# A change to a kernel

A Trainium2 kernel in raw Bass. Each change is traced through the code before it is run; then its result is given, and at the end why.

## The inputs

From the reference program:

~~~python
D_MODEL = 1024
BATCH = 1
SEQ = 512
DEPTH = 2
D_RNN = 1024
RNN_BLOCKS = 16
RNN_BLOCK = D_RNN // RNN_BLOCKS
CONV_WIDTH = 4
LRU_C = 8.0
N_HEADS = 16
QK_NOPE = 64
QK_ROPE = 32
V_HEAD = 64
Q_LORA = 384
KV_LORA = 256
ROPE_THETA = 10000.0
Q_BLOCK = 128
D_MIX = N_HEADS * V_HEAD
IN_WIDTH = 2 * D_RNN + Q_LORA + KV_LORA + QK_ROPE + 2 * D_MIX
D_FF = 3 * D_MODEL
FFN_CONV_WIDTH = 3
ALPHA = (2 * DEPTH) ** 0.25
BETA = (8 * DEPTH) ** -0.25
EPS = 1e-6
NEG_INF = -1e30
HY_WIDTH = D_MODEL // 4
HY_GROUPS = 4
ATT_WIDTH = D_MODEL // 2
ATT_HEADS = 4
ATT_HEAD_DIM = ATT_WIDTH // (2 * ATT_HEADS)
POOL_WINDOWS = (2, 4, 8, 16)
POOL_WIDTH = D_MODEL - HY_WIDTH - ATT_WIDTH
POOL_GROUP = POOL_WIDTH // len(POOL_WINDOWS)
IN_WIDTH_2 = 3 * HY_WIDTH + 3 * ATT_WIDTH + POOL_WIDTH
ROPE_THETA_2 = 500000.0
ROPE_DIM = ATT_HEAD_DIM // 4
HY_EMB = 33
HY_BANDS = (HY_EMB - 1) // 2
HY_FILTER_HIDDEN = 64
HY_DECAY_TARGET = 1e-2
HY_FAST_DECAY = 0.3
HY_SLOW_DECAY = 1.5
HY_SHIFT = 0.0
def setup_inputs(seed=0):
    out = dict(first_inputs(seed))
    for name, value in second_inputs(seed + 1).items():
        if name != "x":
            out[name + "_2"] = value
    return out
def setup_inputs(seed=0):
    import zlib
    import numpy as np
    out = dict(_drawn_inputs(seed))
    spreads = {}
    factors = {'gx_b': 8.0,
     'ga_b': 27.099,
     'q_norm_g': 8.0,
     'kv_norm_g': 8.0,
     'ffn_conv_b': 3.672,
     'hy_conv_b_2': 3.948,
     'hy_fb1_2': 6.194,
     'hy_freq1_2': 5.392,
     'hy_fb2_2': 4.656,
     'hy_freq2_2': 5.101,
     'att_lq1_2': 7.924,
     'att_lk1_2': 5.522,
     'att_lk2_2': 11.13,
     'att_subln_g_2': 3.466,
     'pool_b_2': 7.706,
     'pool_scale_2': 4.454,
     'moe_bgc_2': 7.952,
     'moe_bgf_2': 25.298,
     'ple_bg_2': 26.165,
     'att_lq2_2': 4.401}
    for name, (base, spread) in spreads.items():
        noise = np.random.default_rng([zlib.crc32(name.encode()), seed]).standard_normal(out[name].shape)
        drawn = base * np.exp(spread * noise) if base else spread * noise
        out[name] = jnp.asarray(drawn.astype(out[name].dtype))
    for name, factor in factors.items():
        out[name] = (out[name] * factor).astype(out[name].dtype)
    return out
~~~

## The kernel

This version passes the check below. Parts that the changes do not touch are left out, as marked.

~~~python
from contextlib import ExitStack
import numpy as np
import concourse.bass as bass
from concourse import mybir
F32 = mybir.dt.float32
F32R = mybir.dt.float32r
I32 = mybir.dt.int32
ALU = mybir.AluOpType
ACT = mybir.ActivationFunctionType
AXX = mybir.AxisListType.X
ds = bass.ds
P = 128
S = 512
D = 1024
DEPTH = 2
HEAD = 1
C8 = D // P
ALPHA = float((2 * DEPTH) ** 0.25)
# ... lines 19 to 22 left out
FC = FF // P
SCALE1 = float((NOPE + ROPE) ** -0.5)
EPS1 = 1e-6
PAIRS = HEADS // 2
# ... lines 27 to 39 left out
DOWN_PER = FC // 8
U_OUT = U_ATT + ATT_UNITS
U_UP = U_OUT + OUT_UNITS
U_DOWN = U_UP + UP_UNITS
U1 = U_DOWN + DOWN_PER * C8
# ... lines 45 to 59 left out
    at, out = 0, {}
# ... lines 61 to 70 left out
        self.sem, self.n, self.off = sem, 0, 0
# ... lines 72 to 92 left out
    def at(self, name, kb, shape, dt=F32):
        size = int(np.prod(shape[1:])) * 4
        off = self.base + int(kb * 1024)
        assert off + size <= self.end, (name, off + size - self.end)
        return self.nc.alloc_sbuf_tensor_at(name, shape, dt, offset=off)
class Shared:
    def __init__(self, nc, mem, ps):
        self.ps = ps
        self.xh = mem.at("xh", 0, [P, C8, S], F32R)
        self.xl = mem.at("xl", 16, [P, C8, S], F32R)
        self.ring = mem.at("ring", 32, [P, RAW, 8 * P])
        self.wh = mem.at("wh", 48, [P, SPLIT, 8, P], F32R)
        self.wl = mem.at("wl", 56, [P, SPLIT, 8, P], F32R)
        self.z = mem.at("z", 64, [P, C8, S])
        self.par2 = mem.at("par2", 200, [P, NPAR2])
        self.ones_d = mem.at("ones_d", 207.25, [P, P])
        self.eps = mem.at("eps", 207.0625, [P, 4])
        self.tk = mem.at("tk_1", 207.125, [P, 6, 4])
# ... lines 111 to 114 left out
def split_unit(g, nc, sem, sh, slot, split_slot, n, apart=None):
# ... lines 116 to 120 left out
    nc.gpsimd.tensor_tensor(lo, raw, hi, ALU.subtract).then_inc(sem["w_split"], 1)
# ... lines 122 to 126 left out
            sp.wait_ge(sem["w_split"], u + 1)
# ... lines 128 to 132 left out
                sp.wait_ge(sem["w_split"], i * RAW + (u + j + 1))
# ... lines 134 to 139 left out
        g.wait_ge(sem["unit_done"], n + 1)
# ... lines 141 to 160 left out
def three(nc, out, wh, wl, xh, xl, first, last, **kw):
    nc.tensor.matmul(out, wh, xh, start=first, stop=False, **kw)
    nc.tensor.matmul(out, wh, xl, start=False, stop=False, **kw)
    return nc.tensor.matmul(out, wl, xh, start=False, stop=last, **kw)
def unit_products(pe, nc, sem, sh, xh, xl, bank, n, parity, first=True, last=True, ready=None, order=range(8), apart=None):
    pe.wait_ge(sem["w_split"], n + 1)
    wh, wl = apart or (sh.wh[:, parity, :, :], sh.wl[:, parity, :, :])
    for k in order:
        if ready is not None and k in ready:
            pe.wait_ge(sem[ready[k][0]], ready[k][1])
        mm = three(nc, bank, wh[:, k, :], wl[:, k, :], xh[:, k, :], xl[:, k, :],
# ... lines 172 to 186 stand in the diff
    return at
def shifted_norm(nc, sem, sh, r, z0, x0, t0, ident, ones_c, ones_d, eps, eps_copy, gain, shift, sqb, sqa, za, tk, of_x):
    ps, z, xh, xl = sh.ps, sh.z, sh.xh, sh.xl
# ... lines 190 to 192 left out
    delta, square, var, std, rstd, part = (tk[:, n, :] for n in range(6))
    class Tensor:
        def first_mean(self, pe):
            pe.wait_ge(sem["z_ready"], z0 + 1)
# ... lines 197 to 209 left out
            pe.wait_ge(sem["z_ready"], z0 + C8)
# ... lines 211 to 236 left out
                V.scalar_tensor_tensor(z[:, m, :], z[:, m, :], ALPHA, bank, ALU.mult, ALU.add).then_inc(sem["z_ready"], 1)
            else:
                V.tensor_tensor(z[:, m, :], z[:, m, :], bank, ALU.add).then_inc(sem["z_ready"], 1)
            dve.wait_ge(sem["z_ready"], z0 + m + 1)
# ... lines 241 to 277 left out
    class Scalar:
# ... lines 279 to 283 left out
            nc.scalar.activation(eps_copy, eps, ACT.Sqrt).then_inc(sem["sqrt_there"], 1)
        def squares(self, act, m):
            if m < 2:
                act.wait_ge(sem["zs_ready"], 2 * r + m + 1)
            else:
                act.wait_ge(sem["z_ready"], z0 + m + 1)
                act.wait_ge(sem["sq_acc"], r * (C8 - 2) + (m - 2 if m > 2 else 1))
            nc.scalar.activation(sqb[:, m % 2, :], z[:, m, :], ACT.Square).then_inc(sem["sq_part"], 1)
        def root(self, act):
            act.wait_ge(sem["var_ready"], r + 1)
            nc.scalar.activation(std, var, ACT.Sqrt, bias=eps).then_inc(sem["std_there"], 1)
# ... lines 295 to 301 stand in the diff
            if m:
# ... lines 303 to 310 left out
                g.wait_ge(sem["xa_ready"], x0 + k + 1)
                nc.gpsimd.tensor_tensor(xl[:, k, :], z[:, k, :], xh[:, k, :], ALU.subtract).then_inc(sem["x_ready"], 1)
    return Tensor(), Vector(), Scalar(), Pool()
def entry_sums(nc, sem, sh, r, x0, ident, ones_d, bias, shift_b, eps, sqb, sqa, tk):
    ps, z = sh.ps, sh.z
# ... lines 316 to 326 left out
                pe.wait_ge(sem["xa_ready"], x0 + k + 1)
# ... lines 328 to 336 left out
    class Vector:
        def shift(self, dve, do):
            V = nc.vector
            dve.wait_ge(sem["bias_mm"], 1)
            do(V.reduce_sum(part[:, 0:1], ps_bias, AXX))
            do(V.tensor_scalar(shift_b, bias, part[:, 0:1], None, ALU.subtract))
# ... lines 343 to 357 left out
                act.wait_ge(sem["xa_ready"], x0 + k + 1)
# ... lines 359 to 365 left out
                                         ).then_inc(sem["xa_ready"], 1)
# ... lines 367 to 380 left out
def entry_norm(nc, sem, sh, ident, par, g0, b0, tk):
    ps, z, xh, xl = sh.ps, sh.z, sh.xh, sh.xl
# ... lines 383 to 386 left out
        mm.then_inc(sem["in_rstd"], 1)
    def vector(dve, do):
        V = nc.vector
        for k in range(2):
            do(V.tensor_tensor(z[:, k, :], z[:, k, :], ps_delta, ALU.subtract))
        dve.wait_ge(sem["in_rstd"], 1)
        for k in range(C8):
            V.tensor_tensor(z[:, k, :], z[:, k, :], ps_rstd, ALU.mult).then_inc(sem["in_rows"], 1)
            if k + 2 < C8:
                do(V.tensor_tensor(z[:, k + 2, :], z[:, k + 2, :], ps_delta, ALU.subtract))
    def scalar(act):
# ... lines 398 to 411 stand in the diff
def reduce_angle(dve, nc, step, r, ang, n):
# ... lines 413 to 418 left out
def first_block(nc, mem, sh, d_x, d_pos, d_cst, d_w, d_gw, d_par, d_par2):
    with ExitStack() as ctx:
        ps, xh, xl = sh.ps, sh.xh, sh.xl
        at = mem.at
        qt = at("qt", 64, [P, 2, S])
        rt = at("rt", 68, [P, 2, S])
# ... lines 425 to 452 left out
        cst, ones_d, eps, par2, tk, apart_next = sh.cst, sh.ones_d, sh.eps, sh.par2, sh.tk, sh.apart
# ... lines 454 to 460 left out
        ones_c = at("ones_c", 203.1875, [P, P])
# ... lines 462 to 468 stand in the diff
                 "kpe_sum", "kpe_ready", "dve_step", "ang_ready", "sin_ready", "abs_ready", "expl_ready", "lru_ready", "half_ready",
# ... lines 470 to 473 left out
        sem, sem_range = sems(nc, ctx, names)
# ... lines 475 to 478 left out
        def col(layer, name, k=0):
            return one(pars[layer], k + PAR1[name][0])
# ... lines 481 to 536 left out
                        sp.wait_ge(sem["x_ready"], at("x_ready", 0))
# ... lines 538 to 551 left out
                nc.gpsimd.memset(ones_d[:, :], 1.0 / D).then_inc(sem["consts"], 1)
                nc.gpsimd.memset(ones_c[:, :], 1.0 / P).then_inc(sem["consts"], 1)
                nc.gpsimd.memset(eps[:, 3:4], EPS1).then_inc(sem["consts"], 1)
                nc.gpsimd.memset(eps[:, 0:1], LN_EPS).then_inc(sem["consts"], 1)
                nc.gpsimd.memset(eps[:, 1:2], 1e-6).then_inc(sem["consts"], 1)
# ... lines 557 to 560 left out
                g.wait_ge(sem["w_split"], 1)
                nc.gpsimd.tensor_tensor(lo, raw, hi, ALU.subtract).then_inc(sem["w_split"], 1)
# ... lines 563 to 594 left out
                pe.sem_inc(sem["unit_done"], SPLIT)
# ... lines 596 to 598 left out
                        unit_products(pe, nc, sem, sh, xh, xl, bank, at("w_split", n), parity, **kw)
                    if layer:
                        two_units(pe, nc, sem, sh, xh, xl, (ps[:, 0, :], ps[:, 1, :]), layer * U1, 0, at("x_ready", -C8))
# ... lines 602 to 606 left out
                    pe.wait_ge(sem["consts"], 5)
# ... lines 608 to 626 left out
                        pe.wait_ge(sem["w_split"], at("w_split", n + 1))
# ... lines 628 to 637 left out
                            mm.then_inc(sem["unit_done" if t == 3 else "v_mm"], 1)
# ... lines 639 to 660 left out
                        mm.then_inc(sem["unit_done" if half else "q_mm"], 1)
# ... lines 662 to 669 left out
                            pe.wait_ge(sem["w_split"], at("w_split", n + 1))
# ... lines 671 to 674 left out
                            mm.then_inc(sem["unit_done"], 1)
# ... lines 676 to 710 left out
                        pe.wait_ge(sem["w_split"], at("w_split", n + 1))
# ... lines 712 to 725 left out
                    pe.wait_ge(sem["w_split"], at("w_split", U_QK0 + 1))
# ... lines 727 to 772 left out
                            pe.wait_ge(sem["z_ready"], at("z_ready", m - 3))
# ... lines 774 to 783 left out
                    two_units(pe, nc, sem, sh, xh, xl, (ps[:, 0, :], ps[:, 1, :]), at("w_split", U_UP), U_UP % 2, at("x_ready", 0))
# ... lines 785 to 792 left out
                            pe.wait_ge(sem["z_ready"], at("z_ready", C8 + m - 3))
# ... lines 794 to 816 left out
                act.wait_ge(sem["consts"], 5)
# ... lines 818 to 822 left out
                        act.wait_ge(sem["unit_done"], at("unit_done", SPLIT + u + 1))
# ... lines 824 to 855 left out
                        act.wait_ge(sem["unit_done"], at("unit_done", SPLIT + U_X + m + 1))
# ... lines 857 to 873 left out
                                act.wait_ge(sem["unit_done"], at("unit_done", SPLIT + U_V + c + 1))
# ... lines 875 to 882 left out
                        act.wait_ge(sem["unit_done"], at("unit_done", SPLIT + g_unit(m) + 1))
# ... lines 884 to 886 left out
                            act.wait_ge(sem["unit_done"], at("unit_done", SPLIT + qk_unit(h // 2) + 1))
# ... lines 888 to 926 left out
                        act.wait_ge(sem["unit_done"], at("unit_done", SPLIT + gate_unit(p, 0) + 1))
                        nc.scalar.activation(tb[:, :], ps[:, 6, :], ACT.Tanh, scale=0.5).then_inc(sem["gb_sig"], 1)
                        evac_pt(h + 1)
                        act.wait_ge(sem["unit_done"], at("unit_done", SPLIT + gate_unit(p, 1) + 1))
# ... lines 931 to 946 left out
                                act.wait_ge(sem["unit_done"], at("unit_done", SPLIT + f * 2 + (U_UP + half + 1)))
# ... lines 948 to 969 left out
                                        sh.wh[:, 0, :, :].rearrange("p a b -> p (a b)"), ALU.subtract).then_inc(sem["w_split"], 1)
# ... lines 971 to 1082 left out
                            dve.wait_ge(sem["unit_done"], at("unit_done", SPLIT + qk_unit(h // 2) + 1))
# ... lines 1084 to 1162 left out
                    def do(ins):
                        step.step(dve, ins)
# ... lines 1165 to 1169 left out
                            dve.wait_ge(sem["unit_done"], at("unit_done", SPLIT + u0 + (m + 1) * per_tile))
# ... lines 1171 to 1203 left out
EXPERTS, GROUPS, DE = 16, 4, 256
EC = DE // P
PLE = 256
NF = S // P
NG = NF // 2
TILES = EXPERTS + 7
# ... lines 1210 to 1216 stand in the diff
V_POOL = 0
# ... lines 1218 to 1226 left out
V_PLEG = V_OUT + C8
U2 = V_PLEG + C8
# ... lines 1229 to 1235 left out
RT, NRT = columns([("tri", P), ("iota", P), ("base", EXPERTS), ("over", EXPERTS), ("tile", TILES), ("tok", 8),
                   ("spare", TILES - EXPERTS), ("first", 4)])
TAB, NTAB = columns([("z", S), ("win", 4 * HW), ("trig", 2 * S), ("icnt", PC * S)])
PADW = 8
# ... lines 1240 to 1246 stand in the diff
        "pool_y": PC, "poolm_mm": PC, "pool_done": PC, "vt_mm": HYC, "vt_hi": HYC, "vt_ready": HYC, "dft_mm": 3 * NG, "even_out": NF,
        "spec_evac": 2 * NF, "ys_ready": NG, "hy_done": HYC, "lam_prod": 1, "lam_mm": 1, "lam_exp": 1, "s_mm2": 4 * AHEADS,
        "nmax2": 4 * AHEADS, "p_ready2": 8 * AHEADS, "a_ready2": 4 * AHEADS, "t_mm2": 4 * AHEADS, "at_ready": 4 * AHEADS,
# ... lines 1250 to 1264 stand in the diff
        pexp = at_("pexp", 64, [P, 2, 2, S])
# ... lines 1266 to 1287 left out
        pw = at_("pw", 180.5, [P, 2, S + 2 * PADW])
        spec = at_("spec", 172, [P, 8, S])
        ew = at_("ew", 80, [P, EW_BUFS, EW_UP + EW_DOWN])
        yg = at_("yg", 80, [P, 8, D])
# ... lines 1292 to 1311 left out
        sil = at_("sil", 152, [P, DE])
        hact = at_("hact", 153, [P, DE])
        hactT = at_("hactT", 154, [P, EC, P])
        xr = at_("xr", 156, [P, 4, D])
        xg = at_("xg", 156, [P, 2, D])
        ew_l = at_("ew_l", 80, [P, EW_BUFS, EW_UP + EW_DOWN], F32R)
        ew_h = at_("ew_h", 0, [P, HI_SLOTS, D], F32R)
        xgT_h = at_("xgT_h", 164, [P, C8, P], F32R)
        xgT_l = at_("xgT_l", 28, [P, C8, P], F32R)
        y_a = at_("y_a", 168, [P, D])
        y_b = at_("y_b", 188, [P, D])
        tk = at_("tk", 192, [P, 5, 4])
# ... lines 1324 to 1330 stand in the diff
        fold = at_("fold", 165, [P, 20])
        logits = at_("logits", 196, [P, S])
        rt = at_("rt2", 198, [P, NRT])
# ... lines 1334 to 1336 left out
        cst = at_("cst2", 204.625, [P, NCST2])
# ... lines 1338 to 1346 left out
        names = (STREAM_SEMS + LN_SEMS + SHIFT_SEMS + ["par_in2", "cst_in2", "tab_in", "trig_in", "p_in", "proj_evac2", "cos_done", "ot_taken", "hy_tap",
# ... lines 1348 to 1352 left out
                 "router_ready", "logit_mm", "logits", "route_mm", "r_max", "r_exp", "picks", "rank_mm", "slot_mm", "slots", "spare_ready", "idx_ready", "half_ready2",
# ... lines 1354 to 1360 stand in the diff
        def col(name, k=0, n=1, rows=P):
            at_ = PAR2[name][0] + k
            return par[0:rows, at_:at_ + n]
# ... lines 1364 to 1382 left out
        LAST_FIRST = (6, 7, 0, 1, 2, 3, 4, 5)
        entry = entry_norm(nc, sem, sh, sh.cst[:, 0:P], par, PAR2["in_g"][0], PAR2["in_b"][0], tk1)
# ... lines 1385 to 1388 left out
        with nc.Block() as block:
            @block.sync
            def _(sp):
                for layer in range(DEPTH):
                    at = counts(layer, PER2)
                    if layer == 0:
                        sp.sem_inc(sem["par_in2"], 16)
                    a, w = TAB["z"]
                    sp.dma_start(emb[:, :], d_tab[:, a:a + w]).then_inc(sem["tab_in"], 16)
# ... lines 1398 to 1407 stand in the diff
                        sp.dma_start(w_to, d_pw[ds(2 * layer + part, 1)].rearrange("a p n -> p (a n)")).then_inc(sem["p_in"], 16)
                    if layer == 0:
                        sp.wait_ge(sem["in_rstd"], 1)
                        sp.dma_start(cst[:, :], d_cst).then_inc(sem["cst_in2"], 16)
                    stream_units(sp, sem, sh.ring, d_w, first_unit, layer * U2, layer * U2 + V_OUT + 2)
# ... lines 1413 to 1415 left out
                    sp.wait_ge(sem["unit_done"], at("unit_done", SPLIT + V_PLEG))
# ... lines 1417 to 1432 left out
                    for j in range(EXPERTS - EW_BUFS + 1):
                        if j + EW_BUFS < EXPERTS:
                            sp.wait_ge(sem["up_mm"], at("up_mm", UP_PARTS * (j + 1)))
                            load_up(j + EW_BUFS)
                        if j:
                            sp.wait_ge(sem["dn_mm"], at("dn_mm", j))
                            load_down(j - 1 + EW_BUFS)
# ... lines 1440 to 1448 stand in the diff
                    sp.dma_start(out[:, k, :], z[:, k, :]).then_inc(sem["stored"], 16)
                sp.wait_ge(sem["stored"], 16 * C8)
            @block.gpsimd
            def _(g):
                step = Count(sem["pool_step"])
                g.sem_inc(sem["w_split"], SPLIT + 1)
# ... lines 1455 to 1457 left out
                for layer in range(DEPTH):
# ... lines 1459 to 1502 left out
                    split_units(g, nc, sem, sh, split, u0 + V_PLEG + SPLIT)
# ... lines 1504 to 1515 stand in the diff
                        g.wait_ge(sem["up_mm"], at("up_mm", UP_PARTS * (j - EW_BUFS + 1)))
                        if k >= 2:
                            g.wait_ge(sem[f"es_up{k % 2}"], at(f"es_up{k % 2}", 16 * (k // 2)))
                        nc.gpsimd.indirect_dma_start(ew[:, j % EW_BUFS, 0:EW_UP], None, d_eu[:, :],
                                                     bass.IndirectOffsetOnAxis(ap=spare[:, k:k + 1], axis=0),
                                                     bounds_check=last, oob_is_err=False).then_inc(sem[f"es_up{k % 2}"], 16)
                    def spare_down(j):
                        k, last = j - EXPERTS, (layer + 1) * ROWS_E - 1
                        g.wait_ge(sem["dn_mm"], at("dn_mm", j - EW_BUFS + 1))
                        if k >= 2:
                            g.wait_ge(sem[f"es_dn{k % 2}"], at(f"es_dn{k % 2}", 16 * (k // 2)))
                        nc.gpsimd.indirect_dma_start(ew[:, j % EW_BUFS, EW_UP:], None, d_ed[:, :],
                                                     bass.IndirectOffsetOnAxis(ap=spare[:, k:k + 1], axis=0),
                                                     bounds_check=last, oob_is_err=False).then_inc(sem[f"es_dn{k % 2}"], 16)
# ... lines 1530 to 1538 stand in the diff
                    for j in range(TILES):
                        if layer + 1 < DEPTH and j in NEXT_AT:
                            n = u0 + U2 + NEXT_AT.index(j)
                            g.wait_ge(sem["up_mm"], at("up_mm", UP_PARTS * (j + 1)))
                            split_units(g, nc, sem, sh, n, n + 1)
                        if EXPERTS <= j + EW_BUFS < TILES:
                            spare_up(j + EW_BUFS)
                        if j + 3 < TILES:
                            gather_rows(j + 3)
                        if EXPERTS <= j + EW_BUFS - 1 < TILES:
                            spare_down(j + EW_BUFS - 1)
                        if j:
                            scatter_rows(j - 1)
                    scatter_rows(TILES - 1)
# ... lines 1553 to 1558 stand in the diff
                    g.wait_ge(sem[f"es_up{n}"], DEPTH * PER2[f"es_up{n}"])
                    g.wait_ge(sem[f"es_dn{n}"], DEPTH * PER2[f"es_dn{n}"])
                nc.gpsimd.dma_reset(sem_range)
            @block.tensor
            def _(pe):
                pe.sem_inc(sem["unit_done"], SPLIT)
                for layer in range(DEPTH):
# ... lines 1566 to 1632 left out
                    def spectra(n):
                        q, part, parity = n // 4, n // 2 % 2, n % 2
# ... lines 1635 to 1643 left out
                        for half in range(2):
                            b_, t = 4 * part + 2 * parity + half, 2 * parity + half
# ... lines 1646 to 1648 left out
                    def inverse(q):
# ... lines 1650 to 1654 left out
                        for i in range(NF):
                            row = i // 2 * NF + 2 * q + i % 2
                            wh, wl = (w[:, n % 2, 2 * i:2 * i + 2, :].rearrange("p a b -> p (a b)") for w in (sh.wh, sh.wl))
# ... lines 1658 to 1662 left out
                    def scores(n):
# ... lines 1664 to 1669 left out
                        for i, (q, k) in enumerate(((qh, kh), (ql, kh), (qh, kl))):
                            for c in range(2):
                                own = slice(64 * c, 64 * c + 64)
                                mm = T.matmul(ps[:, 2 * (n % 2) + c, :], q[own, b * P:b * P + P], k[own, :], start=i == 0, stop=i == 2,
                                              skip_group_check=True)
# ... lines 1675 to 1881 left out
                    for c in range(4):
# ... lines 1883 to 1887 left out
                            mm = T.transpose(ps[:, 2 * c + k // 4, k % 4 * P:k % 4 * P + P], z[:, k, c * P:c * P + P], ident)
                        mm.then_inc(sem["zt_mm"], 1)
                    pe.wait_ge(sem["zt_taken"], at("zt_taken", 4))
                    for c in range(4):
                        pe.wait_ge(sem["tk_norm"], at("tk_norm", c + 1))
                        for i, k in enumerate(LAST_FIRST):
                            mm = T.transpose(ps[:, k, c * P:c * P + P], yg[:, 2 * c, k * P:k * P + P], ident)
                            if i % 4 == 3:
                                mm.then_inc(sem["xt_mm"], 1)
            @block.scalar
            def _(act):
                for layer in range(DEPTH):
                    at = counts(layer, PER2)
                    A = nc.scalar.activation
# ... lines 1902 to 1955 left out
                    def expo(n):
# ... lines 1957 to 1959 left out
                        for c in range(2):
                            A(pexp[:, n % 2, c, :], ps[:, 2 * (n % 2) + c, :], ACT.Exp,
                              bias=small[:, n % 2, 2 + c:3 + c], accum_out=small[:, n % 2, 4 + c:5 + c]
# ... lines 1963 to 2024 left out
                    A(pT_h[:, :, :], pT[:, :, :], ACT.Copy, scale=0.5).then_inc(sem["pt_hi"], 1)
                    A(late_wh[:, :, :], late_w[:, :, :], ACT.Copy).then_inc(sem["pt_hi"], 1)
                    act.wait_ge(sem["half_ready2"], at("half_ready2", 1))
                    def rows_evac(n):
                        act.wait_ge(sem["xrow_mm"], at("xrow_mm", n + 1))
                        t, half = n // 2, n % 2
                        A(xr[:, t, half * S:half * S + S], ps[:, 4 + half, :], ACT.Copy).then_inc(sem["xrow_evac"], 1)
# ... lines 2032 to 2037 stand in the diff
                            act.wait_ge(sem["pp_done"], at("pp_done", m - 1))
                        to = gate_t[:, m % 2, :] if m < PLE_EARLY else spec[:, m, :]
                        A(to, ps[:, m % 4, :], ACT.Tanh, scale=0.5, bias=half_b[:, m:m + 1]).then_inc(sem["pg_sig"], 1)
                        if m == 1:
                            act.wait_ge(sem["logit_mm"], at("logit_mm", 1))
                            A(logits[:, :], ps[:, 6, :], ACT.Copy).then_inc(sem["logits"], 1)
# ... lines 2044 to 2090 left out
                    for c in range(4):
                        act.wait_ge(sem["tk_mean"], at("tk_mean", c + 1))
                        A(yg[:, 2 * c + 1, :], yg[:, 2 * c, :], ACT.Square, bias=tk[:, 1, c:c + 1], accum_out=tk[:, 2, c:c + 1]
                          ).then_inc(sem["tk_sq"], 1)
                        act.wait_ge(sem["tk_sq"], at("tk_sq", c + 1))
                        A(tk[:, 3, c:c + 1], tk[:, 2, c:c + 1], ACT.Sqrt, scale=1.0 / D, bias=eps[:, 0:1]).then_inc(sem["tk_std"], 1)
                    if layer + 1 < DEPTH:
                        act.wait_ge(sem["par_in2"], at("par_in2", 32))
                    for i, k in enumerate(LAST_FIRST):
                        if i % 4 == 0:
# ... lines 2101 to 2110 stand in the diff
                step = Count(sem["dve_step2"])
                dve.sem_inc(sem["z_ready"], C8)
                for layer in range(DEPTH):
                    at = counts(layer, PER2)
                    V = nc.vector
                    def do(ins):
                        step.step(dve, ins)
# ... lines 2118 to 2377 left out
                    E = EXPERTS
# ... lines 2379 to 2398 left out
                    more, upto, shift = rsc[:, 3, 0:E], rsc[:, 3, E:2 * E], rsc[:, 3, 2 * E:3 * E]
# ... lines 2400 to 2443 left out
                    def weights_low(j, parts):
                        b = j % EW_BUFS
                        for u in parts:
                            n = UP_PARTS * j + u
                            dve.wait_ge(sem["e_hi"], at("e_hi", n + 1))
                            V.tensor_tensor(ew_l[:, b, u * D:u * D + D], ew[:, b, u * D:u * D + D], ew_h[:, n % HI_SLOTS, :], ALU.subtract
                                            ).then_inc(sem["e_lo"], 1)
# ... lines 2451 to 2457 stand in the diff
                        dve.wait_ge(sem["pq_mm"], at("pq_mm", m + 1))
                        V.scalar_tensor_tensor(spec[:, m, :], spec[:, m, :], 1.0, ps[:, m % 4, :], ALU.add, ALU.mult
                                               ).then_inc(sem["pp_done"], 1)
# ... lines 2461 to 2476 left out
                    dve.wait_ge(sem["pp_done"], at("pp_done", C8))
                    turn_evac(0)
                    weights_low(0, (UP_PARTS - 1,))
                    for j in range(TILES):
# ... lines 2481 to 2487 stand in the diff
                            turn_evac(j + 1)
# ... lines 2489 to 2495 stand in the diff
                        if j + 1 < TILES:
                            weights_low(j + 1, (UP_PARTS - 1,))
                    hidden_evac(TILES - 1)
# ... lines 2499 to 2530 stand in the diff
    with ExitStack() as ctx:
        ps = ctx.enter_context(nc.psum_tensor("ps", [P, 8, S], F32))
        mem = Memory(nc)
# ... lines 2534 to 2541 stand in the diff
def _units(w):
# ... lines 2543 to 2550 left out
def _first_layout(a):
    out = {}
    w1, gw, par = [], [], []
    for l in range(DEPTH):
# ... lines 2555 to 2562 left out
        order = [w_in[:, kv0:r0], tile, w_in[:, q0:kv0], w_in[:, 0:D]]
# ... lines 2564 to 2715 left out
~~~

## The check

Each version is built for the chip and then run in the instruction-level simulator with its race detector on. The run must end, and the outputs must be finite and agree with the reference within bounds. A version can fail by a data race, a semaphore race, a deadlock, NaN or inf, wrong values, a read of memory that it has not written, or a refusal by the build. The simulator fills memory that was never written with NaN and refuses most reads of bytes that still belong to an earlier tile. The race detector takes semaphore waits and drains, with what follows from them, as order. Queue order serves between TensorE's matmuls and transposes, except in the row-tile case below; on another engine it does not order a compute instruction's write after an earlier compute instruction's read, whatever the distance. It also counts as data races, when nothing orders them, two engines on one PSUM bank and 32-partition quadrant, reads included; two matmuls from different row tiles of one tiling mode into one bank and quadrant; and two Pool instructions in which different Q7 cores both read or both write the same 16 partitions, the cores being counted from each operand's start partition. A wait on an engine's compute instruction covers its earlier compute instructions. Most reads of SBUF or PSUM bytes last written under another tensor's name are refused, padding included.

## Change 1, to the kernel above

~~~diff
--- before.py
+++ after.py
@@ -172,15 +172,27 @@
                    first and k == order[0], last and k == order[-1])
     mm.then_inc(sem["unit_done"], 1)
 def two_units(pe, nc, sem, sh, xh, xl, banks, n, parity, ready, order=tuple(range(C8)), at_first=1):
+    def high_rows(i, k):
+        pe.wait_ge(sem["xh_ready"], ready + max(i + 1, at_first))
+        if i == 0 and at_first > 1:
+            pe.wait_ge(sem["xa_ready"], ready + at_first)
+        for j in range(2):
+            u = (parity + j) % 2
+            nc.tensor.matmul(banks[j], sh.wh[:, u, k, :], xh[:, k, :], start=i == 0, stop=False, skip_group_check=True)
+            nc.tensor.matmul(banks[j], sh.wl[:, u, k, :], xh[:, k, :], start=False, stop=False, skip_group_check=True)
+    def low_rows(i, k):
+        pe.wait_ge(sem["x_ready"], ready + i + 1)
+        for j in range(2):
+            u = (parity + j) % 2
+            mm = nc.tensor.matmul(banks[j], sh.wh[:, u, k, :], xl[:, k, :], start=False, stop=i == C8 - 1, skip_group_check=True)
+            if i == C8 - 1:
+                mm.then_inc(sem["unit_done"], 1)
     pe.wait_ge(sem["w_split"], n + 2)
     for i, k in enumerate(order):
-        pe.wait_ge(sem["x_ready"], ready + max(i + 1, at_first))
-        for j in range(2):
-            u = (parity + j) % 2
-            mm = three(nc, banks[j], sh.wh[:, u, k, :], sh.wl[:, u, k, :], xh[:, k, :], xl[:, k, :],
-                       i == 0, i == C8 - 1, skip_group_check=True)
-            if i == C8 - 1:
-                mm.then_inc(sem["unit_done"], 1)
+        high_rows(i, k)
+        if i:
+            low_rows(i - 1, order[i - 1])
+    low_rows(C8 - 1, order[-1])
 def counts(layer, per_layer):
     def at(name, value):
         return value + layer * per_layer[name]
@@ -295,7 +307,7 @@
         def normalise(self, act):
             for k in range(C8):
                 act.wait_ge(sem["zn_ready"], r * C8 + k + 1)
-                nc.scalar.activation(xh[:, k, :], z[:, k, :], ACT.Identity, scale=gain(k), bias=shift(k))
+                nc.scalar.activation(xh[:, k, :], z[:, k, :], ACT.Identity, scale=gain(k), bias=shift(k)).then_inc(sem["xh_ready"], 1)
                 nc.scalar.activation(z[:, k, :], z[:, k, :], ACT.Identity, scale=gain(k), bias=shift(k)).then_inc(sem["xa_ready"], 1)
     class Pool:
         def add_squares(self, g, m):
@@ -398,14 +410,14 @@
         for k in range(C8):
             act.wait_ge(sem["in_rows"], k + 1)
             g, b = par[:, g0 + k:g0 + k + 1], par[:, b0 + k:b0 + k + 1]
-            nc.scalar.activation(xh[:, k, :], z[:, k, :], ACT.Identity, scale=g, bias=b)
+            nc.scalar.activation(xh[:, k, :], z[:, k, :], ACT.Identity, scale=g, bias=b).then_inc(sem["xh_ready"], 1)
             nc.scalar.activation(z[:, k, :], z[:, k, :], ACT.Identity, scale=g, bias=b).then_inc(sem["xa_ready"], 1)
     def pool(g):
         for k in range(C8):
             g.wait_ge(sem["xa_ready"], k + 1)
             nc.gpsimd.tensor_tensor(xl[:, k, :], z[:, k, :], xh[:, k, :], ALU.subtract).then_inc(sem["x_ready"], 1)
     return tensor, vector, scalar, pool
-LN_SEMS = ["z_ready", "sqrt_there", "xa_ready", "x_ready"]
+LN_SEMS = ["z_ready", "sqrt_there", "xa_ready", "xh_ready", "x_ready"]
 SHIFT_SEMS = ["shift_mm", "zs_ready", "t_ready", "t_taken", "sq_part", "sq_acc", "za_ready", "sum_part", "sum_mm", "sqs_part", "sqs_mm", "delta_ready", "var_ready",
               "std_there", "rstd_there", "delta_mm", "rstd_mm", "zn_ready"]
 STREAM_SEMS = [f"w_in{j}" for j in range(RAW)] + ["w_turn", "w_hi", "w_split", "unit_done"]
@@ -462,7 +474,7 @@
         apart_x = (at("apart_xh", 80, [P, C8, P], F32R)[:, :, :], at("apart_xl", 84, [P, C8, P], F32R)[:, :, :])
         apart_up = (at("apart_uh", 192, [P, C8, P], F32R)[:, :, :], at("apart_ul", 196, [P, C8, P], F32R)[:, :, :])
         kvraw, krope, qraw = lat[:, 0:KVC, :], lat[:, KVC, :], lat[:, KVC + 1:, :]
-        names = (STREAM_SEMS + SHIFT_SEMS + ["z_ready", "x_ready", "xa_ready", "sqrt_there",
+        names = (STREAM_SEMS + SHIFT_SEMS + ["z_ready", "x_ready", "xa_ready", "xh_ready", "sqrt_there",
                  "gw_in", "par_in", "cst_in", "pos_in", "first_in0", "first_in1", "first_in2", "first_in3", "first_hi0", "first_hi1",
                  "first_xh", "first_xl", "consts", "x_in0", "x_in1", "x_in2", "x_in3",
                  "lat_evac", "x_tap", "conv_ready", "lat_sq", "lat_add", "lat_mm", "lat_std", "lat_rstd", "lat_scaled", "lat_high", "lat_ready",
@@ -1210,7 +1222,6 @@
 EW_UP, EW_DOWN = C8 * 2 * DE, EC * D
 EW_BUFS = 3
 ROWS_E = EXPERTS * P
-PICKS = 2 * S
 NOWHERE = 8192
 UP_PARTS = EW_UP // D
 HI_SLOTS = 7
@@ -1240,7 +1251,9 @@
 HALVES = list(range(8, 16)) + list(range(8)) + list(range(16, 32))
 def turns_of(n, k, of):
     return len(range(k, n, of))
-PER2 = {"w_split": U2, "unit_done": U2, "z_ready": C8, "x_ready": 2 * C8, "xa_ready": 2 * C8, "par_in2": 16, "tab_in": 32,
+def held(j):
+    return j % GROUPS * (EXPERTS // GROUPS) + j // GROUPS if j < EXPERTS else j
+PER2 = {"w_split": U2, "unit_done": U2, "z_ready": C8, "x_ready": 2 * C8, "xa_ready": 2 * C8, "xh_ready": 2 * C8, "par_in2": 16, "tab_in": 32,
         "trig_in": 32, "p_in": 64, "pq_mm": C8, "pq_evac": PLE_EARLY, "rt_in": 16, "proj_evac2": 2 * AC, "cos_done": 2 * AC, "ot_taken": AHEADS, "hy_tap": 3 * HYC, "hy_ready": 3 * HYC, "hy_v": HYC,
         "f_mm": 2, "angle": 2, "sine": 2, "filt_mm": 4, "kf_win": 4, "kf_done": 2, "sqk": 1,
         "norm_mm": 1, "norm_raw": 1, "norm_std": 1, "qk_ready": 2 * AC, "st_hi": AHEADS, "st_lo": AHEADS, "v_ready2": 4, "pool_in": PC, "pool_zero": 1,
@@ -1250,15 +1263,15 @@
         "o_mm2": 4 * AHEADS, "o_sc": 4 * AHEADS, "o_sq": 4 * AHEADS, "o_std": AHEADS, "o_nrm": AHEADS, "ot_mm": AHEADS,
         "att_done": AHEADS, "router_ready": 1, "logit_mm": 1, "logits": 1, "route_mm": 1, "r_max": 2, "r_exp": 2,
         "picks": 1, "rank_mm": 1, "slot_mm": 1, "slots": 1, "spare_ready": 1, "idx_ready": 1, "half_ready2": 1, "xrow_mm": 8,
-        "xrow_evac": 8, "xrow_out": 16 * 4, "xgt_mm": TILES, "xgt_lo": 2 * TILES, "xgt_hi": 2 * TILES, "up_mm": UP_PARTS * TILES,
+        "xrow_evac": 8, "xrow_out": 32 * 4, "xgt_mm": TILES, "xgt_lo": 2 * TILES, "xgt_hi": 2 * TILES, "up_mm": UP_PARTS * TILES,
         "e_hi": UP_PARTS * TILES, "e_lo": UP_PARTS * TILES, "silu": TILES,
         "hact": TILES, "hactt_mm": TILES, "hactt": TILES, "dn_half": TILES, "dn_mm": TILES, "y_lo": TILES, "y_hi": TILES,
-        "zt_mm": 4, "zt_taken": 4, "tk_mean": 4, "tk_sq": 4, "tk_std": 4, "tk_norm": 4, "xt_mm": 8, "pg_sig": C8, "pp_done": C8, "pt_hi": 4, "pt_lo": 4,
+        "zt_mm": 4, "zt_taken": 4, "tk_mean": 4, "tk_sq": 4, "tk_std": 4, "tk_rstd": 4, "tk_norm": 4, "xt_mm": 8, "pg_sig": C8, "pp_done": C8, "pt_hi": 4, "pt_lo": 4,
         **{f"xg_in{n}": 16 * turns_of(TILES, n, 2) for n in range(2)}, **{f"y_out{n}": 16 * turns_of(TILES, n, 2) for n in range(2)},
         **{f"ew_{w}{n}": 16 * turns_of(EXPERTS, n, EW_BUFS) for w in ("up", "dn") for n in range(EW_BUFS)},
         **{f"es_{w}{n}": 16 * turns_of(TILES - EXPERTS, n, 2) for w in ("up", "dn") for n in range(2)},
-        **{f"yg_in{c}": 32 for c in range(4)}}
-def second_block(nc, mem, sh, sems_before, d_cst, d_tab, d_w, first_unit, d_par, d_p, d_pw, d_rt, d_eu, d_ed, xrows, ypicks, out):
+        **{f"yg_in{c}": 16 for c in range(4)}}
+def second_block(nc, mem, sh, sems_before, d_cst, d_tab, d_w, first_unit, d_par, d_p, d_pw, d_rt, d_eu, d_ed, xrows, yrows, out):
     with ExitStack() as ctx:
         ps, z, xh, xl = sh.ps, sh.z, sh.xh, sh.xl
         at_ = mem.at
@@ -1324,7 +1337,6 @@
         rtr = at_("rtr", 192, [P, 12, 4, 20])
         idx = at_("idx", 195.75, [P, TILES], I32)
         slot_gate = at_("slot_gate", 195.84375, [P, TILES])
-        dst = at_("dst", 195.9375, [P, TILES], I32)
         spare = at_("spare", 196.0625, [P, TILES - EXPERTS], I32)
         wrap = at_("wrap", 196.125, [P, TILES])
         router = at_("router_w", 164, [P, C8, 32])
@@ -1354,7 +1366,7 @@
                  "rt_in", "xrow_mm", "xrow_evac", "xrow_out", "xg_in0", "xg_in1", "xgt_mm", "xgt_lo", "xgt_hi",
                  "ew_up0", "ew_up1", "ew_up2", "ew_dn0", "ew_dn1", "ew_dn2", "es_up0", "es_up1", "es_dn0", "es_dn1", "e_hi", "e_lo", "up_mm", "silu", "hact", "hactt_mm", "hactt",
                  "dn_half", "dn_mm", "y_lo", "y_hi", "y_out0", "y_out1", "yg_in0", "yg_in1", "yg_in2", "yg_in3", "zt_mm", "zt_taken",
-                 "tk_mean", "tk_sq", "tk_std", "tk_norm", "xt_mm", "pg_sig", "pp_done", "pt_hi", "pt_lo", "pq_mm", "pq_evac", "stored", "in_rstd", "in_rows", "consts"])
+                 "tk_mean", "tk_sq", "tk_std", "tk_rstd", "tk_norm", "xt_mm", "pg_sig", "pp_done", "pt_hi", "pt_lo", "pq_mm", "pq_evac", "stored", "in_rstd", "in_rows", "consts"])
         sem, sem_range = sems(nc, ctx, names)
         def chunk(t, k):
             return t[:, k, :] if isinstance(k, int) else t[:, ds(k, 1), :]
@@ -1398,10 +1410,10 @@
                     a, w = TAB["icnt"]
                     sp.dma_start(icnt[:, :, :], d_tab[:, a:a + w].rearrange("p (a n) -> p a n", a=PC)).then_inc(sem["tab_in"], 16)
                     def load_up(j):
-                        b, row = j % EW_BUFS, layer * ROWS_E + j * P
+                        b, row = j % EW_BUFS, layer * ROWS_E + held(j) * P
                         sp.dma_start(ew[:, b, 0:EW_UP], d_eu[row:row + P, :]).then_inc(sem[f"ew_up{b}"], 16)
                     def load_down(j):
-                        b, row = j % EW_BUFS, layer * ROWS_E + j * P
+                        b, row = j % EW_BUFS, layer * ROWS_E + held(j) * P
                         sp.dma_start(ew[:, b, EW_UP:], d_ed[row:row + P, :]).then_inc(sem[f"ew_dn{b}"], 16)
                     def load_ple(p_to, w_to, part):
                         sp.dma_start(p_to, d_p[ds(layer, 1)].rearrange("a p k t -> p (a k) t")).then_inc(sem["p_in"], 16)
@@ -1440,9 +1452,7 @@
                     sp.wait_ge(sem["y_out0"], at("y_out0", 16 * turns_of(TILES, 0, 2)))
                     sp.wait_ge(sem["y_out1"], at("y_out1", 16 * turns_of(TILES, 1, 2)))
                     for c in range(4):
-                        for q in range(2):
-                            row = (4 * q + c) * P
-                            sp.dma_start(yg[:, 2 * c + q, :], ypicks[row:row + P, :]).then_inc(sem[f"yg_in{c}"], 16)
+                        sp.dma_start(yg[:, 2 * c, :], yrows[c * P:c * P + P, :]).then_inc(sem[f"yg_in{c}"], 16)
                 for i, k in enumerate(LAST_FIRST):
                     done = "x_ready" if i % 2 else "xa_ready"
                     sp.wait_ge(sem[done], DEPTH * PER2[done] + i // 2 + 1)
@@ -1504,12 +1514,12 @@
                     norm.low_parts(g)
                     split_units(g, nc, sem, sh, u0 + V_PLEG + SPLIT, u0 + U2)
                     g.wait_ge(sem["idx_ready"], at("idx_ready", 1))
-                    g.wait_ge(sem["xrow_out"], at("xrow_out", 16 * 4))
+                    g.wait_ge(sem["xrow_out"], at("xrow_out", 32 * 4))
                     def gather_rows(j):
                         if j >= 2:
                             g.wait_ge(sem["xgt_mm"], at("xgt_mm", j - 1))
                         nc.gpsimd.indirect_dma_start(xg[:, j % 2, :], None, xrows[:, :],
-                                                     bass.IndirectOffsetOnAxis(ap=idx[:, j:j + 1], axis=0),
+                                                     bass.IndirectOffsetOnAxis(ap=idx[:, held(j):held(j) + 1], axis=0),
                                                      bounds_check=S - 1, oob_is_err=False).then_inc(sem[f"xg_in{j % 2}"], 16)
                     def spare_up(j):
                         k, last = j - EXPERTS, (layer + 1) * ROWS_E - 1
@@ -1530,9 +1540,12 @@
                     def scatter_rows(j):
                         g.wait_ge(sem["y_lo"], at("y_lo", j + 1))
                         g.wait_ge(sem["y_hi"], at("y_hi", j + 1))
-                        nc.gpsimd.indirect_dma_start(ypicks[:, :], bass.IndirectOffsetOnAxis(ap=dst[:, j:j + 1], axis=0),
+                        if j >= EXPERTS:
+                            g.wait_ge(sem[f"y_out{(j - 1) % 2}"], at(f"y_out{(j - 1) % 2}", 16 * ((j - 1) // 2 + 1)))
+                        nc.gpsimd.indirect_dma_start(yrows[:, :], bass.IndirectOffsetOnAxis(ap=idx[:, held(j):held(j) + 1], axis=0),
                                                      (y_b if j % 2 else y_a)[:, :], None,
-                                                     bounds_check=PICKS - 1, oob_is_err=False).then_inc(sem[f"y_out{j % 2}"], 16)
+                                                     bounds_check=S - 1, oob_is_err=False, compute_op=ALU.add
+                                                     ).then_inc(sem[f"y_out{j % 2}"], 16)
                     gather_rows(0)
                     gather_rows(1)
                     gather_rows(2)
@@ -1553,6 +1566,14 @@
                     if layer + 1 < DEPTH:
                         g.wait_ge(sem["dn_mm"], at("dn_mm", TILES))
                         split_apart(g, nc, sem, sh, u0 + U2 + SPLIT, apart)
+                    for c in range(4):
+                        g.wait_ge(sem["tk_rstd"], at("tk_rstd", c + 1))
+                        nc.gpsimd.tensor_scalar(yg[:, 2 * c, :], yg[:, 2 * c, :], tk[:, 1, c:c + 1], tk[:, 4, c:c + 1], ALU.add, ALU.mult
+                                                ).then_inc(sem["tk_norm"], 1)
+                        for i, k in enumerate(LAST_FIRST):
+                            g.wait_ge(sem["xa_ready"], at("xa_ready", 2 * C8 + i // 2 * 2 + 2))
+                            g.wait_ge(sem["xh_ready"], at("xh_ready", 2 * C8 + i + 1))
+                            nc.gpsimd.tensor_tensor(xl[:, k, :], z[:, k, :], xh[:, k, :], ALU.subtract).then_inc(sem["x_ready"], 1)
                 for n in range(2):
                     g.wait_ge(sem[f"xg_in{n}"], DEPTH * PER2[f"xg_in{n}"])
                     g.wait_ge(sem[f"y_out{n}"], DEPTH * PER2[f"y_out{n}"])
@@ -2032,6 +2053,7 @@
                         if half:
                             act.wait_ge(sem["xrow_evac"], at("xrow_evac", n + 1))
                             act.dma_start(xrows[t * P:t * P + P, :], xr[:, t, :]).then_inc(sem["xrow_out"], 16)
+                            act.dma_start(yrows[t * P:t * P + P, :], xr[:, t, :]).then_inc(sem["xrow_out"], 16)
                     for m in range(C8):
                         act.wait_ge(sem["unit_done"], at("unit_done", SPLIT + V_PLEG + m + 1))
                         if 2 <= m < PLE_EARLY:
@@ -2101,10 +2123,11 @@
                             act.wait_ge(sem["xt_mm"], at("xt_mm", 7 + i // 4))
                         if layer + 1 < DEPTH:
                             g_, b_ = col("in_g", k), col("in_b", k)
-                            A(xh[:, k, :], ps[:, k, :], ACT.Identity, scale=g_, bias=b_)
-                        else:
+                            if i % 2:
+                                act.wait_ge(sem["xa_ready"], at("xa_ready", 2 * C8 + i))
+                            A(xh[:, k, :], ps[:, k, :], ACT.Identity, scale=g_, bias=b_).then_inc(sem["xh_ready"], 1)
+                        elif i % 2 == 0:
                             g_, b_ = con("out_g", k, 1), con("out_b", k, 1)
-                        if layer + 1 < DEPTH or i % 2 == 0:
                             A(z[:, k, :], ps[:, k, :], ACT.Identity, scale=g_, bias=b_).then_inc(sem["xa_ready"], 1)
             @block.vector
             def _(dve):
@@ -2451,7 +2474,6 @@
                     dve.wait_ge(sem["slot_mm"], at("slot_mm", 1))
                     place = ps[:, 6, 0:TILES]
                     do(V.tensor_scalar(wrap[:, :], place, float(S - NOWHERE), -float(S), ALU.is_ge, ALU.mult))
-                    do(V.tensor_scalar(dst[:, :], place, float(NOWHERE), None, ALU.add))
                     do(V.tensor_copy(slot_gate[:, :], ps[:, 6, TILES:2 * TILES]))
                     V.scalar_tensor_tensor(idx[:, :], wrap[:, :], float(NOWHERE), place, ALU.add, ALU.add).then_inc(sem["idx_ready"], 1)
                     for m in range(PLE_EARLY, C8):
@@ -2481,7 +2503,7 @@
                         if j + 1 < TILES:
                             weights_low(j + 1, range(UP_PARTS - 1))
                         if j < C8:
-                            do(V.scalar_tensor_tensor(z[:, j, :], z[:, j, :], ALPHA, spec[:, j, :], ALU.mult, ALU.add))
+                            do(V.scalar_tensor_tensor(z[:, j, :], z[:, j, :], ALPHA - 1.0, spec[:, j, :], ALU.mult, ALU.add))
                         if j:
                             hidden_evac(j - 1)
                         if j + 1 < TILES:
@@ -2489,7 +2511,7 @@
                         dve.wait_ge(sem["silu"], at("silu", j + 1))
                         if j:
                             dve.wait_ge(sem["hactt_mm"], at("hactt_mm", j))
-                        V.scalar_tensor_tensor(hact[:, :], sil[:, :], slot_gate[:, j:j + 1], ps[:, 2 + j % 2, DE:2 * DE],
+                        V.scalar_tensor_tensor(hact[:, :], sil[:, :], slot_gate[:, held(j):held(j) + 1], ps[:, 2 + j % 2, DE:2 * DE],
                                                ALU.mult, ALU.mult).then_inc(sem["hact"], 1)
                         if j:
                             y_evac(j - 1)
@@ -2499,32 +2521,31 @@
                     y_evac(TILES - 1)
                     def pick_rows(c):
                         dve.wait_ge(sem["zt_mm"], at("zt_mm", c + 1))
-                        dve.wait_ge(sem[f"yg_in{c}"], at(f"yg_in{c}", 32))
-                        V.tensor_tensor(yg[:, 2 * c, :], yg[:, 2 * c, :], ps[:, 2 * c:2 * c + 2, :].rearrange("p a b -> p (a b)"), ALU.add
-                                        ).then_inc(sem["zt_taken"], 1)
-                    def row_sum(c):
+                        dve.wait_ge(sem[f"yg_in{c}"], at(f"yg_in{c}", 16))
+                        V.scalar_tensor_tensor(yg[:, 2 * c, :], yg[:, 2 * c, :], 1.0, ps[:, 2 * c:2 * c + 2, :].rearrange("p a b -> p (a b)"),
+                                               ALU.mult, ALU.add, accum_out=tk[:, 0, c:c + 1]).then_inc(sem["zt_taken"], 1)
                         dve.wait_ge(sem["zt_taken"], at("zt_taken", c + 1))
-                        do(V.scalar_tensor_tensor(yg[:, 2 * c, :], yg[:, 2 * c + 1, :], 1.0, yg[:, 2 * c, :], ALU.mult, ALU.add,
-                                                  accum_out=tk[:, 0, c:c + 1]))
                         V.tensor_scalar(tk[:, 1, c:c + 1], tk[:, 0, c:c + 1], -1.0 / D, None, ALU.mult).then_inc(sem["tk_mean"], 1)
                     def row_norm(c):
                         dve.wait_ge(sem["tk_std"], at("tk_std", c + 1))
-                        do(V.reciprocal(tk[:, 4, c:c + 1], tk[:, 3, c:c + 1]))
-                        V.tensor_scalar(yg[:, 2 * c, :], yg[:, 2 * c, :], tk[:, 1, c:c + 1], tk[:, 4, c:c + 1], ALU.add, ALU.mult
-                                        ).then_inc(sem["tk_norm"], 1)
+                        V.reciprocal(tk[:, 4, c:c + 1], tk[:, 3, c:c + 1]).then_inc(sem["tk_rstd"], 1)
                     for c in range(4):
                         pick_rows(c)
-                        row_sum(c)
                         if c:
                             row_norm(c - 1)
                     row_norm(3)
+                    if layer + 1 < DEPTH:
+                        dve.wait_ge(sem["par_in2"], at("par_in2", 32))
                     for i, k in enumerate(LAST_FIRST):
+                        if i % 4 == (0 if layer + 1 < DEPTH else 1):
+                            dve.wait_ge(sem["xt_mm"], at("xt_mm", 7 + i // 4))
                         if layer + 1 < DEPTH:
-                            dve.wait_ge(sem["xa_ready"], at("xa_ready", 2 * C8 + i + 1))
-                            V.tensor_tensor(xl[:, k, :], z[:, k, :], xh[:, k, :], ALU.subtract).then_inc(sem["x_ready"], 1)
+                            k = LAST_FIRST[i ^ 1]
+                            if i % 2:
+                                dve.wait_ge(sem["xh_ready"], at("xh_ready", 2 * C8 + i))
+                            V.tensor_scalar(z[:, k, :], ps[:, k, :], col("in_g", k), col("in_b", k), ALU.mult, ALU.add
+                                            ).then_inc(sem["xa_ready"], 1)
                         elif i % 2:
-                            if i % 4 == 1:
-                                dve.wait_ge(sem["xt_mm"], at("xt_mm", 7 + i // 4))
                             V.tensor_scalar(z[:, k, :], ps[:, k, :], con("out_g", k, 1), con("out_b", k, 1), ALU.mult, ALU.add
                                             ).then_inc(sem["x_ready"], 1)
 def build(nc, d, out):
@@ -2534,8 +2555,8 @@
         sh = Shared(nc, mem, ps)
         sem_range = first_block(nc, mem, sh, d["x"], d["pos"], d["cst"], d["w"], d["gw"], d["par1"], d["par2"])
         xrows = nc.dram_tensor("xrows", (S, D), F32, kind="Internal").ap()
-        ypicks = nc.dram_tensor("ypicks", (PICKS, D), F32, kind="Internal").ap()
-        second_block(nc, mem, sh, sem_range, d["cst2"], d["tab"], d["w"], DEPTH * U1, d["par2"], d["p"], d["pw"], d["rt"], d["eu"], d["ed"], xrows, ypicks, out)
+        yrows = nc.dram_tensor("yrows", (S, D), F32, kind="Internal").ap()
+        second_block(nc, mem, sh, sem_range, d["cst2"], d["tab"], d["w"], DEPTH * U1, d["par2"], d["p"], d["pw"], d["rt"], d["eu"], d["ed"], xrows, yrows, out)
 def _blocks(w):
     k, m = w.shape
     return w.reshape(k // P, P, m // P, P).transpose(2, 1, 0, 3)
~~~

### Trace

1. Hunks, in order.
- `two_units`: split into `high_rows` (waits `xh_ready`, plus `xa_ready` when `at_first > 1`) and `low_rows` (waits `x_ready`), one step apart.
- `normalise` and `entry_norm`: the `xh` write now increments `xh_ready`. The name is added to both blocks' lists and to `PER2` (2*C8 = 16).
- `PICKS` and `dst` removed; `held(j)` reorders experts in loads, gather, scatter and `slot_gate`.
- `xrow_out` 64 to 128, `yg_in` 32 to 16, new `tk_rstd` (4 per layer).
- `scatter_rows`: accumulating scatter into `yrows`, with an extra `y_out` wait for j >= 16.
- Pool tail: new loop over c with the `tk_norm` scaling, and the `xl` subtractions.
- Scalar: second store of `xr`; the tail writes only `xh` when there is a next layer.
- Vector: ALPHA - 1.0, fused sum in `pick_rows`, `row_norm` reduced to the reciprocal, tail writes `z` from PSUM.
- `build`: `yrows` (S, D) replaces `ypicks`.

2. `two_units` order. Trip 0: high rows of order[0] with start=True. Trip 1: high rows of order[1], then low rows of order[0]. Trip 7: high of order[7], low of order[6]; then low of order[7] with stop=True and the `unit_done` increment per bank. Each bank gets 24 matmuls, as before, and the first into each bank carries start. TensorE matmuls run in program order, so the accumulation is intact.

3. Do `xh_ready` values keep step with `x_ready`? Second block, layer 0: entry gives 1..8, the norm 9..16, the tail 17..24. Layer 1's base is 16, so the tail's 17..24 are its entry values. In the first block the next layer's base is `at("x_ready", -C8)`, and `normalise` adds eight per norm on both semaphores. The counts agree on the printed lines; the calls that pass `at_first` in the second block are left out.

4. `held`: j = 0,1,2,3 give 0,4,8,12; j = 4 gives 1; j = 15 gives 3*4+3 = 15; j >= 16 is unchanged. Load rows, idx column and gate column all use `held(j)`, so weights, rows and gates match.

5. Accumulating scatter: the Trainium skill's DMA page warns that an accumulate loses another write landing between its read and its write. Could two such scatters share a row? Tiles 0..3 are of four different groups, so same-group tiles are j and j+4. Whether a token's picks share a group is not printed. The `y_a`/`y_b` reuse would require `y_out` of j+2 before tile j+4's evacuation, but that wait lies in left-out lines. For j = 16 the new wait is `y_out1` >= 16*8 = 128, which covers tiles 1..15 odd. Nothing printed shows a fault here.

6. `yrows` contents: scalar stores the same `xr` rows in `xrows` and `yrows`, 2*16 per t, 128 in all, and Pool waits for 128 before gathering. The base row carries x once, and `z` becomes (ALPHA-1)*x + spec, so the sum is still ALPHA*x + spec + experts. Values agree.

7. `yg_in{c}`: one DMA per c, 16, waited at 16. The fused sum reads one SBUF and one PSUM tensor, within VectorE's limit of one PSUM tensor input. `zt_taken` is waited on before `tk[:, 0]` is used.

8. Scalar and Vector tail on a shared PSUM bank k. Scalar i = 0 reads bank 6 while Vector i = 0 takes LAST_FIRST[1] = bank 7. Vector i = 1 takes bank 6 after `xh_ready` 2*C8+1. Scalar i = 1 reads bank 7 after `xa_ready` 2*C8+1. For i = 2, 3 the banks are 0 and 1 with the same handshake. Each bank's two readers are ordered.

9. Pool tail, by indentation. `for c in range(4):` is followed at one deeper level by the `tk_rstd` wait, the `tensor_scalar` and also `for i, k in enumerate(LAST_FIRST):`. So the eight subtractions stand inside the c loop, not after it, and no `layer + 1 < DEPTH` test guards them. Pool's stream is: scaling c = 0, eight subtractions, scaling c = 1, and so on.

10. Run layer 0. Vector issues the reciprocal for c = 0, `tk_rstd` reaches 1, Pool scales and `tk_norm` becomes 1. Pool then waits, at i = 0, for `xa_ready` >= 2*C8 + 0 + 2 = 18. Who raises it past 16? Only Vector's tail `V.tensor_scalar(z[:, k, :], ps[:, k, :], ...)`, since scalar's tail increment of `xa_ready` is now only for the last layer. Vector's first tail instruction sits behind `dve.wait_ge(sem["xt_mm"], at("xt_mm", 7 + i // 4))`, that is 7.

11. Who raises `xt_mm`? TensorE, two increments per c, each c behind `pe.wait_ge(sem["tk_norm"], at("tk_norm", c + 1))`. With `tk_norm` = 1 it finishes c = 0, giving `xt_mm` = 2, then waits for `tk_norm` = 2. That increment is Pool's scaling of c = 1, which lies behind the wait for `xa_ready` 18.

12. Is there another source of `tk_norm`? The diff removes Vector's `V.tensor_scalar(...).then_inc(sem["tk_norm"], 1)`, and the Pool line is its replacement. Scalar also stands at `xt_mm` 7, so `xh_ready` stays at 16. The cycle is Pool (`xa_ready` 18), Vector (`xt_mm` 7), TensorE (`tk_norm` 2), Pool. It does not depend on timing.

13. Beyond the cycle, `x_ready` would gain 32 instead of 8 per layer and the last layer would wait for `xh_ready` values that nobody gives. Those are never reached.

14. Weighing. New legality points: Pool's `tensor_scalar` uses SBUF operands only, and the accumulating DMA is issued from GpSimd, where accumulation is allowed. The possible `yrows` race in step 5 is unproven. The circular wait is certain on every schedule and is met at the end of layer 0 of the second block. The forecast is a hang.

Verdict before the run: it deadlocks (chance of passing: 2 in 100).

### Result

The version deadlocked.

~~~text
DeadlockException: Deadlock detected!
simulate(): machine quiescent with 57 timeline(s) still parked — deadlock:
  core 0 I-12934: parked on SemWait { wait: SyncWait { sync_type: semaphore, id: 210, ant_name: Some("xa_ready"), wait_mode: sem_ge_imm, wait_value: Some(18), wait_reg: None }, receive_overhead_ns: 8 }
  core 0 I-16530: parked on SemWait { wait: SyncWait { sync_type: semaphore, id: 113, ant_name: Some("tk_norm"), wait_mode: sem_ge_imm, wait_value: Some(2), wait_reg: None }, receive_overhead_ns: 29 }
~~~

## Trying a fix

Steps 9 to 12 found it: the message's `xa_ready` 18 is Pool's wait after scaling c = 0, and `tk_norm` 2 is TensorE's. The subtractions must follow all four scalings and, by step 13, run only where a next layer exists; one `if` supplies both.

~~~diff
--- before.py
+++ after.py
@@ -1571,4 +1571,5 @@
                         nc.gpsimd.tensor_scalar(yg[:, 2 * c, :], yg[:, 2 * c, :], tk[:, 1, c:c + 1], tk[:, 4, c:c + 1], ALU.add, ALU.mult
                                                 ).then_inc(sem["tk_norm"], 1)
+                    if layer + 1 < DEPTH:
                         for i, k in enumerate(LAST_FIRST):
                             g.wait_ge(sem["xa_ready"], at("xa_ready", 2 * C8 + i // 2 * 2 + 2))
~~~

Pool now gives all four `tk_norm` increments before it waits for `xa_ready` 18, so TensorE can bring `xt_mm` to 8 and the Scalar and Vector tails can run. `x_ready` gains eight in layer 0's tail, and the last layer skips the subtractions. The remaining risk is what the hang hid: layer 1's start, and a race between layer 1's accumulating scatters, whose ordering rests partly on left-out lines. A pass is likelier than not. Chance of passing: 82 in 100.

The patched version passed the check.

The run confirms that both layers now finish with agreeing values and without a reported race; the patched version was not run on a chip. The patch cures the fault: the scalings no longer wait behind the tail, and the last layer skips the subtractions. It gives up no part of the change. No hunk was tested alone, so the accumulating scatters, whose order rests partly on left-out lines, are not proven singly.

## Why change 1 failed

The deciding rule comes from the code: an in-order queue must not wait for a value that depends on a later instruction of that same queue. Before the change Vector finished all four row scalings, ending with `row_norm(3)`, before its own loop of subtractions, and the subtraction in that loop stood under `if layer + 1 < DEPTH:`. The Trainium skill's page on debugging hangs lists an unsatisfiable set of semaphore waits as a cause, so a chip would hang too (not run).

The trace in hindsight. The forecast of the trace was right, for the right cause. Steps 9 to 12 decided it, and they hold. Step 13 is false in "`x_ready` would gain 32 instead of 8 per layer": a tail of 8 is intended only for layer 0; in the last layer Pool's tail should add 0 and Vector adds 4. The unguarded last-layer waits that it names are real, and the patched version removes them. Step 3 is false where it has `normalise` add to both semaphores: `normalise` raises `xh_ready` and `xa_ready`, and the `x_ready` increments are those of Pool's subtractions. Steps 3 and 5 leaned on left-out lines. The `yrows` doubt of step 5 stays in the patched version; its simulator pass does not settle it for a chip.

To carry over. When work moves to another engine's queue, check the nesting of the moved loop, and follow each new wait back through the other engines to see whether it needs an increment that stands later on the same queue. Check also that the last layer still produces every value waited for.
